# A change to a kernel

A Trainium2 kernel in raw Bass. Each change is traced through the code before it is run; then its result is given, and at the end why.

## The inputs

From the reference program:

~~~python
D_MODEL = 1024
BATCH = 1
SEQ = 256
DEPTH = 2
CHUNK = 64
N_META = 16
A_HEADS = 8
A_HEAD_DIM = 64
A_WIDTH = A_HEADS * A_HEAD_DIM
W_LORA = 64
A_LORA = 64
G_LORA = 128
A_IN = 3 * A_WIDTH + W_LORA + A_LORA + G_LORA
A_SPLITS = [A_WIDTH, 2 * A_WIDTH, 3 * A_WIDTH, 3 * A_WIDTH + W_LORA, 3 * A_WIDTH + W_LORA + A_LORA]
LNX_EPS = 64e-5
B_WIDTH = 512
CONV_WIDTH = 31
C_WIDTH = 512
POOL_WINDOWS = (2, 4, 8, 16)
C_GROUPS = len(POOL_WINDOWS)
C_GROUP_DIM = C_WIDTH // C_GROUPS
N_BRANCH = 3
IN_WIDTH = A_IN + 2 * B_WIDTH + C_WIDTH + N_BRANCH * D_MODEL
IN_SPLITS = [A_IN, A_IN + 2 * B_WIDTH, A_IN + 2 * B_WIDTH + C_WIDTH]
D_FF = 2816
N_EXPERTS = 8
TOP_K = 2
MOE_BLOCK = 256
N_DENSE = (DEPTH + 1) // 2
N_MOE = DEPTH // 2
RMS_EPS = 1e-6
LN_EPS = 1e-5
kernel_name = 'hybrid_stream_encoder_block'
~~~

The reference program's inputs, by name, type and shape:

~~~text
x: float32 [1, 256, 1024]
meta_tokens: float32 [16, 1024]
mix_norm_g: float32 [2, 1024]
w_in: float32 [2, 1024, 6400]
gate_b: float32 [2, 3072]
a_mu: float32 [2, 1792]
a_w0: float32 [2, 512]
a_w2: float32 [2, 64, 512]
a_a0: float32 [2, 512]
a_a2: float32 [2, 64, 512]
a_g2: float32 [2, 128, 512]
a_kk: float32 [2, 512]
a_ka: float32 [2, 512]
a_rk: float32 [2, 8, 64]
a_lnx_w: float32 [2, 512]
a_lnx_b: float32 [2, 512]
b_conv_w: float32 [2, 31, 1, 512]
b_conv_b: float32 [2, 512]
b_ln_g: float32 [2, 512]
b_ln_b: float32 [2, 512]
c_pool_w: float32 [2, 4, 128, 128]
c_scale: float32 [2, 512]
proj_a: float32 [2, 512, 1024]
proj_b: float32 [2, 512, 1024]
proj_c: float32 [2, 512, 1024]
w_out: float32 [2, 1024, 1024]
ffn_norm_g: float32 [2, 1024]
ffn_gate: float32 [1, 1024, 2816]
ffn_up: float32 [1, 1024, 2816]
ffn_down: float32 [1, 2816, 1024]
router_w: float32 [1, 1024, 8]
router_b: float32 [1, 8]
exp_gate: float32 [1, 8, 1024, 2816]
exp_up: float32 [1, 8, 1024, 2816]
exp_down: float32 [1, 8, 2816, 1024]
final_norm_g: float32 [1024]
~~~

## The kernel

This version passes the check below. Parts that the changes do not touch are left out, as marked.

~~~python
from contextlib import ExitStack
import numpy as np
import concourse.bass as bass
from concourse import mybir
F32 = mybir.dt.float32
U8 = mybir.dt.uint8
I32 = mybir.dt.int32
ALU = mybir.AluOpType
ACT = mybir.ActivationFunctionType
AX_X = mybir.AxisListType.X
P = 128
D = 1024
KD = D // P
SEQ = 256
META = 16
T = META + SEQ
DEPTH = 2
HD = 64
NPAIR = 4
AW = NPAIR * P
A_TILES, C_TILES, B_TILES = 14, 4, 8
A_IN = A_TILES * P
TAPS = 31
PADC = 16
F = 2816
FT = F // P
E = 8
SLOTS = 128
PASSES = SEQ // SLOTS
CHUNKS = [(0, META)] + [(META + i * HD, HD) for i in range(SEQ // HD)]
NCH = len(CHUNKS)
RMS_EPS, LN_EPS, LNX_EPS = 1e-6, 1e-5, 64e-5
DECAY = float(np.exp(-0.5))
COLS = dict(gate_b=(0, 24), w0=(24, 4), a0=(28, 4), mix_g=(32, 8), mu=(40, 14), kk=(54, 4), ka=(58, 4), rk=(62, 4),
            lnx_w=(66, 4), lnx_b=(70, 4), conv_b=(74, 4), b_g=(78, 4), b_b=(82, 4), c_scale=(86, 4), ffn_g=(90, 8))
NPAR = 98
CF = dict(ident=(0, 128), head_mean=(128, 128), d_mean=(256, 128), c_mean=(384, 128), strict64=(512, 128),
          incl64=(640, 64), strict16=(704, 32), incl16=(736, 16), inv_win=(752, 64), before=(816, 128),
          ones=(944, 128), slot=(1072, 128), eps=(1200, 3))
NCF = 1203
CU_SCAN = 0
CU_64 = T * NPAIR
CU_16 = CU_64 + 6 * 2 * 128
NCU = CU_16 + 4 * 2 * 32
ARENA = 37632
RING = 11
UNIT = 1024
Z_ORDER = [12, 13, 4, 5, 6, 7, 0, 1, 2, 3, 8, 9, 10, 11] + [22, 23, 24, 25] + list(range(14, 22))
W_IN_UNITS = 26
MIX_UNITS = W_IN_UNITS + 3 * 4 * 3 + 8
FFN_UNITS = 11 * 4 + FT
MOE_UNIT0 = 2 * MIX_UNITS + FFN_UNITS
assert FFN_UNITS % RING == 0
def constants():
    f = np.zeros((P, NCF), np.float32)
    u = np.zeros((P, NCU), np.float32)
    def put(name, a):
        f[:a.shape[0], CF[name][0]:CF[name][0] + a.shape[1]] = a
# ... lines 59 to 75 left out
    put("inv_win", np.tile(np.concatenate([1.0 / np.minimum(np.arange(1, 17), 2 << j) for j in range(4)])[None], (P, 1)))
    put("before", i[:, None] < i[None])
    put("ones", np.ones((P, P)))
    put("slot", np.tile(i[None], (P, 1)))
    put("eps", np.tile(np.array([RMS_EPS, LN_EPS, LNX_EPS])[None], (P, 1)))
    starts = np.ones(T)
    starts[[o for o, _ in CHUNKS]] = 0
    u[:, CU_SCAN:CU_SCAN + NPAIR * T] = np.tile(starts, NPAIR)[None]
    return f, u
def build(nc, x, meta, w_in, lora, g2, pool_w, params, conv_w, proj_a, proj_b, proj_c, w_out,
          ffn_gate, ffn_up, ffn_down, router_w, router_b, exp_gate, exp_up, exp_down, final_g, const_f, const_u, out):
    ctx = ExitStack()
    with ctx:
        def sb(name, cols, dt=F32):
            return ctx.enter_context(nc.sbuf_tensor(name, [P, cols], dt))
        def sem(name):
            return ctx.enter_context(nc.semaphore(name))
        ps = ctx.enter_context(nc.psum_tensor("ps", [P, 8, 512], F32))
        ring = sb("ring", RING * UNIT)
# ... lines 95 to 103 left out
        rout_w = sb("rout_w", KD * E)
        rout_b = sb("rout_b", E)
        arena = sb("arena", ARENA)
        at = [0]
        def take(n):
            v = arena[:, at[0]:at[0] + n]
            at[0] += n
            return v
        hT = take(KD * T).rearrange("p (k t) -> p k t", k=KD)
        nT = take(KD * T).rearrange("p (k t) -> p k t", k=KD)
        mixer_at = at[0]
        merged_flat = take(KD * T)
        merged = merged_flat.rearrange("p (k t) -> p k t", k=KD)
        sq = merged
        pool1 = merged_flat[:, 0:4 * (T + PADC)].rearrange("p (j t) -> p j t", j=4)
        pool2 = merged_flat[:, 4 * (T + PADC):7 * (T + PADC)].rearrange("p (j t) -> p j t", j=3)
        stage = arena[:, at[0]:at[0] + NCU]
        za = take(A_TILES * (T + 1)).rearrange("p (j t) -> p j t", j=A_TILES)
        zr, zk, zv = (za[:, 4 * i:4 * i + 4, 1:T + 1] for i in range(3))
        yA, bonus = zr, zk
        chunk_at = at[0]
        region = take(2 * 4608)
        tmp = [region[:, i * NPAIR * T:(i + 1) * NPAIR * T] for i in range(7)]
        tm = [t.rearrange("p (j t) -> p j t", j=NPAIR) for t in tmp]
        xt = region[:, 0:3 * D].rearrange("p (i d) -> p i d", i=3)
        bd_a, bd_b, bd_k, bd_v, pair_ar = (take(2 * NPAIR * T) for _ in range(5))
        zc = take(NPAIR * (T + PADC)).rearrange("p (j t) -> p j t", j=NPAIR)
        glu = take(NPAIR * (T + TAPS - 1)).rearrange("p (j t) -> p j t", j=NPAIR)
        yB_flat = take(NPAIR * T)
        yB = yB_flat.rearrange("p (j t) -> p j t", j=NPAIR)
        yC = take(NPAIR * T).rearrange("p (j t) -> p j t", j=NPAIR)
        th2 = take(2 * T).rearrange("p (j t) -> p j t", j=2)
        state = take(NPAIR * P).rearrange("p (j v) -> p j v", j=NPAIR)
        chunk_decay = take(NCH * NPAIR).rearrange("p (c j) -> p c j", c=NCH)
        nrm = take(T)
        mixer_end = at[0]
        def cb(b, slot, w, rows, n=1):
            o = b * 4608 + slot * 512
            return region[0:rows, o:o + 4 * w].rearrange("p (j c) -> p j c", j=NPAIR)
        at[0] = mixer_at + KD * T
        hid_flat = take(FT * T)
        hid = hid_flat.rearrange("p (f t) -> p f t", f=FT)
        hid_e = hid_flat[:, 0:FT * SLOTS].rearrange("p (f s) -> p f s", f=FT)
        fth = take(4 * T).rearrange("p (r t) -> p r t", r=4)
        ftm = take(2 * T).rearrange("p (r t) -> p r t", r=2)
        ntok = take(2 * D).rearrange("p (i d) -> p i d", i=2)
        hres = take(2 * D).rearrange("p (i d) -> p i d", i=2)
        xe_flat = take(KD * SLOTS)
        xe = xe_flat.rearrange("p (k s) -> p k s", k=KD)
        ye = take(D)
        pick = take(2 * SLOTS).rearrange("p (i s) -> p i s", i=2)
        pickw = take(2 * SLOTS).rearrange("p (i s) -> p i s", i=2)
        pickT = take(2 * P)
        lg, eq1, eq2, first1, first2, cnt1, lg2, gw, sel, pos0, pos1 = (
            take(2 * E).rearrange("p (i e) -> p i e", i=2) for _ in range(11))
        mx = take(2 * 6).rearrange("p (i c) -> p i c", c=6)
        count_f = take(E)
        count_i = take(E)
        fg = take(D)
        ssq = take(4)
        assert at[0] <= mixer_end, (at[0], mixer_end)
        def c_(name, rows=P):
            return cf[0:rows, CF[name][0]:CF[name][0] + CF[name][1]]
        def p_(l, name, j=None):
            o, w = COLS[name]
            o += l * NPAR
            return par[:, o:o + w] if j is None else par[:, o + j:o + j + 1]
        def wide(ap, n):
            return ap.unsqueeze(2).broadcast_to([ap.shape[0], ap.shape[1], n])
        def block(buf, rows, j, o, n):
            return buf[0:rows, j * 2 * T + 2 * o:j * 2 * T + 2 * o + 2 * n]
        def halves(buf, part, h, o, n, chunks):
            v = buf[part, :].rearrange("p (j c) -> p j c", j=NPAIR)[:, :, 2 * o:2 * o + 2 * n * chunks]
            return v.rearrange("p j (c h n) -> p j c h n", h=2, n=n)[:, :, :, h]
        def cols(v, part, o, n, chunks):
            return v[part, :, o:o + n * chunks].rearrange("p j (c n) -> p j c n", n=n)
        ALLP, LOW, HIGH = slice(0, P), slice(0, HD), slice(HD, P)
        SPANS = [(0, META, 1), (META, HD, NCH - 1)]
# ... lines 182 to 186 left out
        ring_used = sem("ring_used")
# ... lines 188 to 207 left out
        w_prod, w_dve, w_act = sem("w_prod"), sem("w_dve"), sem("w_act")
# ... lines 209 to 218 left out
        hu_ready, hu_gate, hu_taken = sem("hu_ready"), sem("hu_gate"), sem("hu_taken")
        down_ready, down_taken = sem("down_ready"), sem("down_taken")
        tr_ready, tr_taken, res_taken = sem("tr_ready"), sem("tr_taken"), sem("res_taken")
        logit_ready, gap_ready, gap_exp = sem("logit_ready"), sem("gap_ready"), sem("gap_exp")
        sel_ready, pos_ready, route_done = sem("sel_ready"), sem("pos_ready"), sem("route_done")
        pick_ready, gather_ready, gather_taken = sem("pick_ready"), sem("gather_ready"), sem("gather_taken")
        moe_step = sem("moe_step")
        y_ready, y_taken = sem("y_ready"), sem("y_taken")
        scat_ready, scat_taken = sem("scat_ready"), sem("scat_taken")
        fin_sq, fin_done, out_sent = sem("fin_sq"), sem("fin_done"), sem("out_sent")
        CONST_DMAS = 4
        def c0_of(l):
            return 0 if l < DEPTH - 1 else META
        def levels(n):
            return 5 if n == HD else 3
        GROUPS = [[0, 1], [2, 3], [4]]
# ... lines 235 to 253 left out
        ORDER = wkv_schedule()
        prod_at = {key: i + 1 for i, key in enumerate(ORDER)}
        def taker(g):
            return "act" if g in ("TB", "TK", "TV", "TN", "R", "U", "Y") or g[0] == "W" else "dve"
# ... lines 258 to 261 left out
        def wkv_count(l, c, g):
            return l * len(ORDER) + prod_at[(c, g)]
        def taken(eng, l, c, g):
            if taker(g) == "act":
                eng.wait_ge(w_act, l * len(act_at) + act_at[(c, g)])
            else:
                eng.wait_ge(w_dve, l * len(dve_at) + dve_at[(c, g)])
        BANK = {"M1": 0, "M2": 1, "TB": 2, "TK": 3, "TV": 0, "TN": 1, "W": 2, "P": 3, "Q": 0, "R": 1, "U": 2, "Y": 3, "S": 0}
        def kind_of(g):
            return g[0] if g[0] in "WPQ" else g
        def before_in_bank(c, g):
            seq = [k for k in ORDER if k[0] % 2 == c % 2]
            for k in reversed(seq[:seq.index((c, g))]):
                if BANK[kind_of(k[1])] == BANK[kind_of(g)]:
                    return k
            return None
        def mr(b, which, rows):
            at_ = b * 4608 + S_MR * 512 + which * 256
            return region[0:rows, at_:at_ + 2 * rows].rearrange("p (j c) -> p j c", j=NPAIR)
        S_W, S_NT, S_X, S_XT, S_MAK, S_MR, S_V, S_B, S_K = range(9)
        blk = ctx.enter_context(nc.Block())
        @blk.sync
        def _(sp):
            def slot(u):
                return ring[:, (u % RING) * UNIT:(u % RING + 1) * UNIT]
            def unit(u, shape, src, n=0):
                if not isinstance(n, int) or u >= RING:
                    sp.wait_ge(ring_used, u - RING + 1 + n * FFN_UNITS)
                dst = slot(u) if shape is None else slot(u).rearrange("p (k c) -> p k c", k=shape)
                sp.dma_start(dst, src).then_inc(ring_in[u % RING], 16)
            def columns(u, w, c, n=0):
                v = w.rearrange("(k p) c -> p k c", p=P)
                for h in range(2):
                    unit(u + h, 4, v[:, 4 * h:4 * h + 4, c:c + 256], n)
            def swiglu_units(u, wg, wu, wd, n=0):
                for g in range(FT // 2):
                    columns(u, wg, 256 * g, n)
                    columns(u + 2, wu, 256 * g, n)
                    u += 4
                for ft in range(FT):
                    unit(u, None, wd[ft * P:(ft + 1) * P, :], n)
                    u += 1
# ... lines 304 to 318 left out
                    u += FFN_UNITS
            assert u == MOE_UNIT0
            wg, wu, wd = (w.rearrange("a e r c -> (a e) r c") for w in (exp_gate, exp_up, exp_down))
            with sp.Fori(0, E) as e:
                swiglu_units(MOE_UNIT0, *(w[bass.ds(e, 1)].rearrange("a r c -> (a r) c") for w in (wg, wu, wd)), n=e)
            sp.wait_ge(route_done, 1)
            with sp.register("passes") as passes:
                sp.reg_mov(passes, E)
                for q in range(1, PASSES):
                    with sp.Fori(0, E) as e:
                        count = sp.value_load(count_i[0:1, bass.ds(e, 1)].bitcast(I32))
                        with sp.If(count > q * SLOTS):
                            n = sp.snap(passes)
                            swiglu_units(MOE_UNIT0, *(w[bass.ds(e, 1)].rearrange("a r c -> (a r) c") for w in (wg, wu, wd)), n=n)
                            sp.reg_add(passes, passes, 1)
            sp.wait_ge(fin_done, 2)
            for i in range(2):
                sp.dma_start(out[0, i * P:(i + 1) * P, :], ntok[:, i, :]).then_inc(out_sent, 16)
            sp.wait_ge(out_sent, 32)
        @blk.gpsimd
        def _(pool):
# ... lines 340 to 348 left out
            def small(l):
                pool.dma_start(lora_w[:, :], lora[l]).then_inc(small_in, 16)
                pool.dma_start(g2_w[:, :], g2[l]).then_inc(small_in, 16)
                pool.dma_start(pool_wt[:, :].rearrange("p (j d) -> p j d", j=NPAIR),
                               pool_w[l].rearrange("j c d -> c j d")).then_inc(small_in, 16)
# ... lines 354 to 380 left out
        def _(pe):
# ... lines 382 to 384 left out
            def open_unit(u, n=0):
                if isinstance(n, int):
                    pe.wait_ge(ring_in[u % RING], 16 * (u // RING + 1))
                else:
                    pe.wait_ge(ring_in[u % RING], 16 * (u // RING + 1) + n * (16 * (FFN_UNITS // RING)))
                first_of_unit[0] = u > 0
                return ring[:, (u % RING) * UNIT:(u % RING + 1) * UNIT]
            def mmu(*a, **k):
                ins = mm(*a, **k)
                if first_of_unit[0]:
                    ins.then_inc(ring_used, 1)
                first_of_unit[0] = False
                return ins
            def column_pair(u, outs, rhs, n=0):
                for h in range(2):
                    w = open_unit(u + h, n).rearrange("p (k c) -> p k c", k=4)
                    for i, o in enumerate(outs):
                        for k in range(4):
                            last = mmu(o, w[:, k, i * P:(i + 1) * P], rhs(4 * h + k),
                                       start=(h == 0 and k == 0), stop=(h == 1 and k == 3))
                        if h == 1:
                            yield i, last
            def ssq(m, c0):
                pe.wait_ge(sq_done, m + 1)
                for k in range(KD):
                    last = mm(ps[:, 7, 0:T - c0], c_("d_mean"), sq[:, k, c0:T], start=(k == 0), stop=(k == KD - 1))
                last.then_inc(ssq_ready, 1)
# ... lines 412 to 420 left out
            for l in range(DEPTH):
# ... lines 422 to 466 left out
                for c, g in ORDER:
# ... lines 468 to 475 left out
                    X, XT, NT, W = (cb(b, s, rows, rows) for s in (S_X, S_XT, S_NT, S_W))
                    V, B_, K_ = (cb(b, s, P, rows) for s in (S_V, S_B, S_K))
                    MAK = cb(b, S_MAK, rows, rows)
                    MRB, MRK = mr(b, 0, rows), mr(b, 1, rows)
# ... lines 480 to 513 left out
                            last = nc.tensor.transpose(bank[0:rows, j * rows:(j + 1) * rows], W[:, j, :], c_("ident", rows)[:, 0:rows])
# ... lines 515 to 592 left out
                if l == 0:
                    for g in range(FT // 2):
                        b4 = 4 * (g % 2)
                        if g >= 2:
                            pe.wait_ge(hu_taken, 2 * (g - 1))
                        for t, last in column_pair(u, [ps[:, b4, 0:T], ps[:, b4 + 1, 0:T]], lambda k: nT[:, k, :]):
                            pass
                        for t, last in column_pair(u + 2, [ps[:, b4 + 2, 0:T], ps[:, b4 + 3, 0:T]], lambda k: nT[:, k, :]):
                            last.then_inc(hu_ready, 1)
                        u += 4
                    pe.wait_ge(hu_taken, FT)
                    for ft in range(FT):
                        w = open_unit(u)
# ... lines 606 to 609 left out
            N = SEQ
            for i, src in enumerate((nT, hT)):
                for tt in range(2):
                    for h in range(2):
                        for k in range(4):
                            last = nc.tensor.transpose(ps[:, 4 * i + 2 * tt + h, k * P:(k + 1) * P],
                                                       src[:, 4 * h + k, META + tt * P:META + (tt + 1) * P], ident)
                        last.then_inc(tr_ready, 1)
            pe.wait_ge(moe_in, 48)
            pe.wait_ge(tr_taken, 4)
            pe.wait_ge(res_taken, 4)
            for tt in range(2):
                for k in range(KD):
                    last = mm(ps[:, 0, tt * E:(tt + 1) * E], nT[:, k, META + tt * P:META + (tt + 1) * P],
                              rout_w[:, k * E:(k + 1) * E], start=(k == 0), stop=(k == KD - 1))
            last.then_inc(logit_ready, 1)
            pe.wait_ge(sel_ready, 1)
            mm(ps[:, 1, 0:E], c_("before"), sel[:, 0, :], start=True, stop=True)
            mm(ps[:, 1, E:2 * E], c_("ones"), sel[:, 0, :], start=True, stop=False)
            mm(ps[:, 1, E:2 * E], c_("before"), sel[:, 1, :], start=False, stop=True)
            mm(ps[:, 1, 2 * E:3 * E], c_("ones"), sel[:, 0, :], start=True, stop=False)
            mm(ps[:, 1, 2 * E:3 * E], c_("ones"), sel[:, 1, :], start=False, stop=True).then_inc(pos_ready, 1)
            pe.wait_ge(route_done, 1)
            def expert_pass(n):
                pe.wait_ge(pick_ready, n * 1 + 1)
                for tt in range(2):
                    last = nc.tensor.transpose(ps[:, 6, tt * P:(tt + 1) * P], pickw[:, tt, :], ident)
                last.then_inc(gather_ready, 1)
                for h in range(2):
                    for k in range(4):
                        for tt in range(2):
                            last = mm(ps[:, 4 + h, k * P:(k + 1) * P], ntok[:, tt, (4 * h + k) * P:(4 * h + k + 1) * P],
                                      pick[:, tt, :], start=(tt == 0), stop=(tt == 1))
                    last.then_inc(gather_ready, 1)
                pe.wait_ge(gather_taken, n * 3 + 3)
                u = MOE_UNIT0
                for g in range(FT // 2):
                    b2 = 2 * (g % 2)
                    if g >= 2:
                        pe.wait_ge(hu_taken, n * FT + FT + 2 * (g - 1))
                    for t, last in column_pair(u, [ps[:, b2, 0:SLOTS], ps[:, b2 + 1, 0:SLOTS]], lambda k: xe[:, k, :], n):
                        pass
                    for t, last in column_pair(u + 2, [ps[:, b2, SLOTS:2 * SLOTS], ps[:, b2 + 1, SLOTS:2 * SLOTS]], lambda k: xe[:, k, :], n):
                        last.then_inc(hu_ready, 1)
                    u += 4
                for ft in range(FT):
                    if ft in (0, FT - 2):
                        pe.wait_ge(hu_taken, n * FT + FT + (FT - 2 if ft == 0 else FT))
                    w = open_unit(u, n)
                    for h in range(2):
                        last = mmu(ps[:, 6 + h, :], hid_e[:, ft, :], w[:, h * 512:(h + 1) * 512], start=(ft == 0), stop=(ft == FT - 1))
                    u += 1
                last.then_inc(y_ready, 1)
                pe.wait_ge(y_taken, n * 2 + 2)
                for tt in range(2):
                    for h in range(2):
                        mm(ps[:, 4 + 2 * tt + h, :], pickT[:, tt * P:(tt + 1) * P], ye[:, h * 512:(h + 1) * 512],
                           start=True, stop=True).then_inc(scat_ready, 1)
                pe.wait_ge(scat_taken, n * 4 + 4)
            with pe.Fori(0, E) as e:
                expert_pass(e)
# ... lines 671 to 679 left out
        def _(act):
# ... lines 681 to 684 left out
            act.dma_start(cf[:, :], const_f).then_inc(const_in, 16)
            act.dma_start(par[:, :].rearrange("p (l c) -> p l c", l=DEPTH), params.rearrange("l p c -> p l c")).then_inc(const_in, 16)
            act.dma_start(stage, const_u).then_inc(const_in, 16)
            act.dma_start(taps[:, :].rearrange("p (l c) -> p l c", l=DEPTH), conv_w.rearrange("l p c -> p l c")).then_inc(const_in, 16)
            def squares(m, c0):
                act.wait_ge(h_ready, m + 1)
                af(sq[:, :, c0:T], hT[:, :, c0:T], ACT.Square).then_inc(sq_done, 1)
                act.wait_ge(ssq_ready, m + 1)
                af(nrm[:, c0:T], ps[:, 7, 0:T - c0], ACT.Sqrt, bias=eps(0)).then_inc(root_done, 1)
            def eps(i):
                return c_("eps")[:, i:i + 1]
            act.wait_ge(const_in, 16 * CONST_DMAS)
            for l in range(DEPTH):
# ... lines 698 to 764 left out
                for i in range(24):
# ... lines 766 to 777 left out
                    j = 8 * b + i % 8
                    af(th2[:, i % 2, c0:T], ps[:, 2 * (i % 2) + 1, 0:T - c0], ACT.Tanh, scale=0.5, bias=half[:, j:j + 1]).then_inc(gate_done, 1)
                squares(2 * l + 1, c0)
                if l == 0:
                    for ft in range(FT):
                        act.wait_ge(hu_ready, ft + 1)
                        if ft >= 4:
                            act.wait_ge(hu_taken, ft - 3)
                        af(fth[:, ft % 4, :], ps[:, 4 * (ft // 2 % 2) + ft % 2, 0:T], ACT.Tanh, scale=0.5).then_inc(hu_gate, 1)
            for i in range(4):
                act.wait_ge(tr_ready, i + 1)
                af(ntok[:, i // 2, i % 2 * 512:(i % 2 + 1) * 512], ps[:, i, :], ACT.Copy).then_inc(tr_taken, 1)
            act.wait_ge(gap_ready, 1)
            af(mx[:, :, 3], mx[:, :, 2], ACT.Exp).then_inc(gap_exp, 1)
            act.wait_ge(route_done, 1)
            def expert_pass(n):
                act.wait_ge(gather_ready, n * 3 + 1)
                af(pickT, ps[:, 6, 0:2 * P], ACT.Copy).then_inc(gather_taken, 1)
                for h in range(2):
                    act.wait_ge(gather_ready, n * 3 + 2 + h)
                    af(xe[:, 4 * h:4 * h + 4, :], ps[:, 4 + h, :].rearrange("p (k s) -> p k s", k=4), ACT.Copy).then_inc(gather_taken, 1)
                for ft in range(FT):
                    act.wait_ge(hu_ready, n * FT + FT + ft + 1)
                    act.wait_ge(hu_taken, n * FT + FT + ft - 3)
                    af(fth[:, ft % 4, 0:SLOTS], ps[:, 2 * (ft // 2 % 2) + ft % 2, 0:SLOTS], ACT.Tanh, scale=0.5).then_inc(hu_gate, 1)
                act.wait_ge(y_ready, n + 1)
                for h in range(2):
                    af(ye[:, h * 512:(h + 1) * 512], ps[:, 6 + h, :], ACT.Copy).then_inc(y_taken, 1)
            with act.Fori(0, E) as e:
                expert_pass(e)
            with act.register("passes") as passes:
                act.reg_mov(passes, E)
                for q in range(1, PASSES):
                    with act.Fori(0, E) as e:
                        count = act.value_load(count_i[0:1, bass.ds(e, 1)].bitcast(I32))
                        with act.If(count > q * SLOTS):
                            expert_pass(act.snap(passes))
                            act.reg_add(passes, passes, 1)
                act.wait_ge(scat_taken, act.snap(passes) * 4)
            for i in range(2):
                af(xe_flat, hres[:, i, :], ACT.Square, accum_out=ssq[:, i:i + 1]).then_inc(fin_sq, 1)
                act.wait_ge(fin_sq, i + 1)
            for i in range(2):
                af(ssq[:, i:i + 1], ssq[:, i:i + 1], ACT.Sqrt, scale=1.0 / D, bias=eps(0)).then_inc(root_done, 1)
        @blk.vector
        def _(dve):
# ... lines 824 to 827 left out
            def mark(semaphore):
                counts[semaphore.name] = counts.get(semaphore.name, 0) + 1
                latest[:] = [semaphore, counts[semaphore.name]]
            def settle():
                dve.wait_ge(*latest)
            def op(ins):
                steps[0] += 1
                ins.then_inc(dve_step, 1)
                mark(dve_step)
                return steps[0]
            def link(ins):
                dve.wait_ge(dve_step, op(ins))
            def norm(m, g, l, c0):
                dve.wait_ge(root_done, 5 * l + (1 if m % 2 == 0 else 5))
                settle()
                link(v.reciprocal(nrm[:, c0:T], nrm[:, c0:T]))
                settle()
                for k in range(KD):
                    v.scalar_tensor_tensor(nT[:, k, c0:T], hT[:, k, c0:T], p_(l, g, k), nrm[:, c0:T], ALU.mult, ALU.mult).then_inc(n_ready, 1)
                    mark(n_ready)
# ... lines 848 to 856 left out
            for l in range(DEPTH):
# ... lines 858 to 865 left out
                def mix(tiles, scratch):
                    a, n = tiles[0], len(tiles)
                    settle()
                    link(v.tensor_tensor(scratch[:, 0:n, :], za[:, a:a + n, 0:T], za[:, a:a + n, 1:T + 1], ALU.subtract))
                    settle()
                    for i, j in enumerate(tiles):
                        last = v.scalar_tensor_tensor(za[:, j, 1:T + 1], scratch[:, i, :], p_(l, "mu", j), za[:, j, 1:T + 1], ALU.mult, ALU.add)
                        if j != tiles[-1]:
                            op(last)
                    return last
# ... lines 876 to 904 left out
                W_ = T + PADC
# ... lines 906 to 1142 left out
            def first_max(src, m, eq, first):
                settle()
                link(v.tensor_reduce(m, src, AX_X, ALU.max))
                settle()
                link(v.tensor_tensor(eq, src, both(m), ALU.is_equal))
                settle()
                for i in range(2):
                    last = op(v.tensor_tensor_scan(cnt1[:, i, :], c_("ones")[:, 0:E], eq[:, i, :], 0.0, ALU.mult, ALU.add))
                dve.wait_ge(dve_step, last)
                settle()
                link(v.scalar_tensor_tensor(first, cnt1, 1.0, eq, ALU.is_equal, ALU.mult))
# ... lines 1154 to 1191 left out
            def expert_pass(e, n, pos):
                for tt in range(2):
                    v.tensor_scalar(pick[:, tt, :], c_("slot"), pos[:, tt, bass.ds(e, 1)], None, ALU.is_equal)
                for tt in range(2):
                    last = v.tensor_scalar(pickw[:, tt, :], c_("slot"), pos[:, tt, bass.ds(e, 1)], gw[:, tt, bass.ds(e, 1)], ALU.is_equal, ALU.mult)
                last.then_inc(pick_ready, 1)
                for ft in range(FT):
                    b2 = 2 * (ft // 2 % 2) + ft % 2
                    dve.wait_ge(hu_gate, n * FT + FT + ft + 1)
                    dve.wait_ge(hu_taken, n * FT + FT + ft)
                    v.scalar_tensor_tensor(ftm[:, ft % 2, 0:SLOTS], fth[:, ft % 4, 0:SLOTS], 1.0, ps[:, b2, 0:SLOTS], ALU.add, ALU.mult).then_inc(moe_step, 1)
                    dve.wait_ge(moe_step, n * FT + ft + 1)
                    v.scalar_tensor_tensor(hid_e[:, ft, :], ftm[:, ft % 2, 0:SLOTS], 0.5, ps[:, b2, SLOTS:2 * SLOTS], ALU.mult, ALU.mult).then_inc(hu_taken, 1)
                for tt in range(2):
                    for h in range(2):
                        dve.wait_ge(scat_ready, n * 4 + 2 * tt + h + 1)
                        part = hres[:, tt, h * 512:(h + 1) * 512]
                        v.tensor_tensor(part, part, ps[:, 4 + 2 * tt + h, :], ALU.add).then_inc(scat_taken, 1)
                dve.wait_ge(scat_taken, n * 4 + 4)
            with dve.Fori(0, E) as e:
                expert_pass(e, e, pos0)
# ... lines 1213 to 1220 left out
            for i in range(2):
                dve.wait_ge(root_done, 5 * DEPTH + 1 + i)
                link(v.reciprocal(ssq[:, i:i + 1], ssq[:, i:i + 1]))
                v.scalar_tensor_tensor(ntok[:, i, :], hres[:, i, :], ssq[:, i:i + 1], fg, ALU.mult, ALU.mult).then_inc(fin_done, 1)
def kernel(**inputs):
    import concourse.bacc as bacc
    from concourse.bass_utils import run_bass_kernel_spmd
    a = {k: np.asarray(v) for k, v in inputs.items()}
    def channels(v):
        return np.transpose(v.reshape(DEPTH, -1, P), (0, 2, 1))
# ... lines 1231 to 1244 left out
    for name, v in arrays.items():
        given[f"in_{name}"] = np.ascontiguousarray(v)
        args.append(nc.dram_tensor(f"in_{name}", v.shape, mybir.dt.from_np(v.dtype), kind="ExternalInput").ap())
    args.append(nc.dram_tensor("out_0", (1, SEQ, D), F32, kind="ExternalOutput").ap())
# ... lines 1249 to 1252 left out
~~~

## The check

Each version is built for the chip and then run in the instruction-level simulator with its race detector on. The run must end, and the outputs must be finite and agree with the reference within bounds. A version can fail by a data race, a semaphore race, a deadlock, NaN or inf, wrong values, a read of memory that it has not written, or a refusal by the build. The simulator fills memory that was never written with NaN and refuses most reads of bytes that still belong to an earlier tile.

## Change 1, to the kernel above

~~~diff
--- before.py
+++ after.py
@@ -3,6 +3,7 @@
 import concourse.bass as bass
 from concourse import mybir
 F32 = mybir.dt.float32
+F32R = mybir.dt.float32r
 U8 = mybir.dt.uint8
 I32 = mybir.dt.int32
 ALU = mybir.AluOpType
@@ -27,6 +28,8 @@
 E = 8
 SLOTS = 128
 PASSES = SEQ // SLOTS
+FG = F // 256
+SPLITS = 3
 CHUNKS = [(0, META)] + [(META + i * HD, HD) for i in range(SEQ // HD)]
 NCH = len(CHUNKS)
 RMS_EPS, LN_EPS, LNX_EPS = 1e-6, 1e-5, 64e-5
@@ -42,8 +45,10 @@
 CU_64 = T * NPAIR
 CU_16 = CU_64 + 6 * 2 * 128
 NCU = CU_16 + 4 * 2 * 32
-ARENA = 37632
-RING = 11
+ARENA = 33088
+RING = 6
+ERING = 22
+EARLY = 8
 UNIT = 1024
 Z_ORDER = [12, 13, 4, 5, 6, 7, 0, 1, 2, 3, 8, 9, 10, 11] + [22, 23, 24, 25] + list(range(14, 22))
 W_IN_UNITS = 26
@@ -104,6 +109,7 @@
         rout_w = sb("rout_w", KD * E)
         rout_b = sb("rout_b", E)
         arena = sb("arena", ARENA)
+        split = sb("split", SPLITS * 2 * UNIT + 2 * KD * SLOTS + 2 * 2 * 256, F32R)
         at = [0]
         def take(n):
             v = arena[:, at[0]:at[0] + n]
@@ -112,11 +118,6 @@
         hT = take(KD * T).rearrange("p (k t) -> p k t", k=KD)
         nT = take(KD * T).rearrange("p (k t) -> p k t", k=KD)
         mixer_at = at[0]
-        merged_flat = take(KD * T)
-        merged = merged_flat.rearrange("p (k t) -> p k t", k=KD)
-        sq = merged
-        pool1 = merged_flat[:, 0:4 * (T + PADC)].rearrange("p (j t) -> p j t", j=4)
-        pool2 = merged_flat[:, 4 * (T + PADC):7 * (T + PADC)].rearrange("p (j t) -> p j t", j=3)
         stage = arena[:, at[0]:at[0] + NCU]
         za = take(A_TILES * (T + 1)).rearrange("p (j t) -> p j t", j=A_TILES)
         zr, zk, zv = (za[:, 4 * i:4 * i + 4, 1:T + 1] for i in range(3))
@@ -125,13 +126,17 @@
         region = take(2 * 4608)
         tmp = [region[:, i * NPAIR * T:(i + 1) * NPAIR * T] for i in range(7)]
         tm = [t.rearrange("p (j t) -> p j t", j=NPAIR) for t in tmp]
+        merged = region[:, 5 * NPAIR * T:7 * NPAIR * T].rearrange("p (k t) -> p k t", k=KD)
         xt = region[:, 0:3 * D].rearrange("p (i d) -> p i d", i=3)
         bd_a, bd_b, bd_k, bd_v, pair_ar = (take(2 * NPAIR * T) for _ in range(5))
+        sq = pair_ar.rearrange("p (k t) -> p k t", k=KD)
+        pool1 = pair_ar[:, 0:4 * (T + PADC)].rearrange("p (j t) -> p j t", j=4)
+        pool2 = pair_ar[:, 4 * (T + PADC):7 * (T + PADC)].rearrange("p (j t) -> p j t", j=3)
         zc = take(NPAIR * (T + PADC)).rearrange("p (j t) -> p j t", j=NPAIR)
         glu = take(NPAIR * (T + TAPS - 1)).rearrange("p (j t) -> p j t", j=NPAIR)
         yB_flat = take(NPAIR * T)
         yB = yB_flat.rearrange("p (j t) -> p j t", j=NPAIR)
-        yC = take(NPAIR * T).rearrange("p (j t) -> p j t", j=NPAIR)
+        yC = zc[:, :, PADC:]
         th2 = take(2 * T).rearrange("p (j t) -> p j t", j=2)
         state = take(NPAIR * P).rearrange("p (j v) -> p j v", j=NPAIR)
         chunk_decay = take(NCH * NPAIR).rearrange("p (c j) -> p c j", c=NCH)
@@ -140,16 +145,27 @@
         def cb(b, slot, w, rows, n=1):
             o = b * 4608 + slot * 512
             return region[0:rows, o:o + 4 * w].rearrange("p (j c) -> p j c", j=NPAIR)
-        at[0] = mixer_at + KD * T
+        at[0] = mixer_at
         hid_flat = take(FT * T)
         hid = hid_flat.rearrange("p (f t) -> p f t", f=FT)
-        hid_e = hid_flat[:, 0:FT * SLOTS].rearrange("p (f s) -> p f s", f=FT)
         fth = take(4 * T).rearrange("p (r t) -> p r t", r=4)
         ftm = take(2 * T).rearrange("p (r t) -> p r t", r=2)
+        assert at[0] <= mixer_end
+        bd_at = chunk_at + 2 * 4608
+        tail_at = bd_at + 5 * 2 * NPAIR * T
+        eslots = [arena[:, bd_at + i * UNIT:bd_at + (i + 1) * UNIT] for i in range(EARLY)]
+        eslots += [ring[:, u % RING * UNIT:(u % RING + 1) * UNIT] for u in range(MOE_UNIT0, MOE_UNIT0 + RING)]
+        for i in range(2 * KD * T // UNIT):
+            eslots.append(arena[:, i * UNIT:(i + 1) * UNIT])
+        for i in range((mixer_end - tail_at) // UNIT):
+            eslots.append(arena[:, tail_at + i * UNIT:tail_at + (i + 1) * UNIT])
+        assert EARLY * UNIT <= 4 * 2 * NPAIR * T and len(eslots) >= ERING, len(eslots)
+        at[0] = mixer_at
+        hid_t = take(F)
+        eth = take(2 * 256).rearrange("p (r c) -> p r c", r=2)
+        etm = take(2 * 256).rearrange("p (r c) -> p r c", r=2)
         ntok = take(2 * D).rearrange("p (i d) -> p i d", i=2)
         hres = take(2 * D).rearrange("p (i d) -> p i d", i=2)
-        xe_flat = take(KD * SLOTS)
-        xe = xe_flat.rearrange("p (k s) -> p k s", k=KD)
         ye = take(D)
         pick = take(2 * SLOTS).rearrange("p (i s) -> p i s", i=2)
         pickw = take(2 * SLOTS).rearrange("p (i s) -> p i s", i=2)
@@ -157,11 +173,18 @@
         lg, eq1, eq2, first1, first2, cnt1, lg2, gw, sel, pos0, pos1 = (
             take(2 * E).rearrange("p (i e) -> p i e", i=2) for _ in range(11))
         mx = take(2 * 6).rearrange("p (i c) -> p i c", c=6)
-        count_f = take(E)
         count_i = take(E)
         fg = take(D)
         ssq = take(4)
-        assert at[0] <= mixer_end, (at[0], mixer_end)
+        assert at[0] <= bd_at, (at[0], bd_at)
+        if len(eslots) < ERING:
+            eslots.append(arena[:, at[0]:at[0] + UNIT])
+        def parts(o, n, buffers):
+            return [[split[:, o + (2 * b + i) * n:o + (2 * b + i + 1) * n] for i in range(2)] for b in range(buffers)]
+        wsplit = parts(0, UNIT, SPLITS)
+        xe_s = parts(SPLITS * 2 * UNIT, KD * SLOTS, 1)[0]
+        hid_s = parts(SPLITS * 2 * UNIT + 2 * KD * SLOTS, 256, 2)
+        YBANK = {(0, 0): 4, (1, 0): 5, (0, 1): 2, (1, 1): 3}
         def c_(name, rows=P):
             return cf[0:rows, CF[name][0]:CF[name][0] + CF[name][1]]
         def p_(l, name, j=None):
@@ -223,6 +246,12 @@
         sel_ready, pos_ready, route_done = sem("sel_ready"), sem("pos_ready"), sem("route_done")
         pick_ready, gather_ready, gather_taken = sem("pick_ready"), sem("gather_ready"), sem("gather_taken")
         moe_step = sem("moe_step")
+        ering_in = [sem(f"ering_in{i}") for i in range(ERING)]
+        w_hi = sem("w_hi")
+        split_used = sem("split_used")
+        egate_tanh, ehid_done = sem("egate_tanh"), sem("ehid_done")
+        ehid_tr, ehid_hi, ehid_lo = sem("ehid_tr"), sem("ehid_hi"), sem("ehid_lo")
+        xe_lo_done = sem("xe_lo_done")
         y_ready, y_taken = sem("y_ready"), sem("y_taken")
         scat_ready, scat_taken = sem("scat_ready"), sem("scat_taken")
         fin_sq, fin_done, out_sent = sem("fin_sq"), sem("fin_done"), sem("out_sent")
@@ -319,8 +348,32 @@
                     u += FFN_UNITS
             assert u == MOE_UNIT0
             wg, wu, wd = (w.rearrange("a e r c -> (a e) r c") for w in (exp_gate, exp_up, exp_down))
-            with sp.Fori(0, E) as e:
-                swiglu_units(MOE_UNIT0, *(w[bass.ds(e, 1)].rearrange("a r c -> (a r) c") for w in (wg, wu, wd)), n=e)
+            def expert_units(e, n, first, last):
+                g_, u_, d_ = (w[bass.ds(e, 1)].rearrange("a r c -> (a r) c") for w in (wg, wu, wd))
+                gv, uv = (w.rearrange("(k p) c -> p k c", p=P) for w in (g_, u_))
+                for i in range(first, last):
+                    if not isinstance(n, int) or i >= ERING:
+                        sp.wait_ge(ring_used, MOE_UNIT0 + i - ERING + 1 + n * FFN_UNITS)
+                    elif i < EARLY:
+                        sp.wait_ge(w_prod, DEPTH * len(ORDER))
+                    elif i < EARLY + RING:
+                        sp.wait_ge(ring_used, MOE_UNIT0 + (i - EARLY) - RING + 1)
+                    else:
+                        sp.wait_ge(tr_ready, 8)
+                        sp.wait_ge(logit_ready, 1)
+                    dst = eslots[i % ERING]
+                    if i < 4 * FG:
+                        g, r_ = divmod(i, 4)
+                        v, h = ((gv, uv)[r_ // 2], r_ % 2)
+                        sp.dma_start(dst.rearrange("p (k c) -> p k c", k=4), v[:, 4 * h:4 * h + 4, 256 * g:256 * g + 256]).then_inc(ering_in[i % ERING], 16)
+                    else:
+                        ft = i - 4 * FG
+                        sp.dma_start(dst, d_[ft * P:(ft + 1) * P, :]).then_inc(ering_in[i % ERING], 16)
+            expert_units(0, 0, 0, ERING)
+            with sp.Fori(0, E - 1) as e:
+                expert_units(e, e, ERING, FFN_UNITS)
+                expert_units(e + 1, e + 1, 0, ERING)
+            expert_units(E - 1, E - 1, ERING, FFN_UNITS)
             sp.wait_ge(route_done, 1)
             with sp.register("passes") as passes:
                 sp.reg_mov(passes, E)
@@ -328,8 +381,7 @@
                     with sp.Fori(0, E) as e:
                         count = sp.value_load(count_i[0:1, bass.ds(e, 1)].bitcast(I32))
                         with sp.If(count > q * SLOTS):
-                            n = sp.snap(passes)
-                            swiglu_units(MOE_UNIT0, *(w[bass.ds(e, 1)].rearrange("a r c -> (a r) c") for w in (wg, wu, wd)), n=n)
+                            expert_units(e, sp.snap(passes), 0, FFN_UNITS)
                             sp.reg_add(passes, passes, 1)
             sp.wait_ge(fin_done, 2)
             for i in range(2):
@@ -614,6 +666,10 @@
                         for k in range(4):
                             last = nc.tensor.transpose(ps[:, 4 * i + 2 * tt + h, k * P:(k + 1) * P],
                                                        src[:, 4 * h + k, META + tt * P:META + (tt + 1) * P], ident)
+                            if (i, tt, h, k) == (0, 0, 0, 0):
+                                last.then_inc(ring_used, 1)
+                            if (i, tt, h, k) == (0, 0, 0, 1):
+                                last.then_inc(split_used, SPLITS)
                         last.then_inc(tr_ready, 1)
             pe.wait_ge(moe_in, 48)
             pe.wait_ge(tr_taken, 4)
@@ -631,7 +687,7 @@
             mm(ps[:, 1, 2 * E:3 * E], c_("ones"), sel[:, 1, :], start=False, stop=True).then_inc(pos_ready, 1)
             pe.wait_ge(route_done, 1)
             def expert_pass(n):
-                pe.wait_ge(pick_ready, n * 1 + 1)
+                pe.wait_ge(pick_ready, n + 1)
                 for tt in range(2):
                     last = nc.tensor.transpose(ps[:, 6, tt * P:(tt + 1) * P], pickw[:, tt, :], ident)
                 last.then_inc(gather_ready, 1)
@@ -641,29 +697,53 @@
                             last = mm(ps[:, 4 + h, k * P:(k + 1) * P], ntok[:, tt, (4 * h + k) * P:(4 * h + k + 1) * P],
                                       pick[:, tt, :], start=(tt == 0), stop=(tt == 1))
                     last.then_inc(gather_ready, 1)
-                pe.wait_ge(gather_taken, n * 3 + 3)
-                u = MOE_UNIT0
-                for g in range(FT // 2):
-                    b2 = 2 * (g % 2)
-                    if g >= 2:
-                        pe.wait_ge(hu_taken, n * FT + FT + 2 * (g - 1))
-                    for t, last in column_pair(u, [ps[:, b2, 0:SLOTS], ps[:, b2 + 1, 0:SLOTS]], lambda k: xe[:, k, :], n):
-                        pass
-                    for t, last in column_pair(u + 2, [ps[:, b2, SLOTS:2 * SLOTS], ps[:, b2 + 1, SLOTS:2 * SLOTS]], lambda k: xe[:, k, :], n):
-                        last.then_inc(hu_ready, 1)
-                    u += 4
+                xh, xl = xe_s
+                def split_unit(i):
+                    pe.wait_ge(ring_used, n * FFN_UNITS + MOE_UNIT0 + i + 1)
+                    return wsplit[i % SPLITS]
+                def hid_transpose(d):
+                    pe.wait_ge(ehid_done, n * FG + d + 1)
+                    if d >= 2:
+                        pe.wait_ge(ehid_lo, n * FG + d - 1)
+                    for t in range(2):
+                        last = nc.tensor.transpose(ps[:, 2 + d % 2, t * P:(t + 1) * P], hid_t[:, (2 * d + t) * P:(2 * d + t + 1) * P], ident)
+                    last.then_inc(ehid_tr, 1)
+                for i in range(4 * FG):
+                    g, (m, h) = i // 4, divmod(i % 4, 2)
+                    if i == 4 * (FG - 1):
+                        hid_transpose(0)
+                    if i % 4 == 0 and g >= 2:
+                        pe.wait_ge(ehid_done, n * FG + g - 1)
+                    wh, wl = split_unit(i)
+                    if i < 2:
+                        pe.wait_ge(xe_lo_done, n * 2 + 1 + h)
+                    dst = ps[:, 4 * m + g % 2, 0:256]
+                    for k in range(4):
+                        x_, c = slice((4 * h + k) * SLOTS, (4 * h + k + 1) * SLOTS), slice(k * 256, (k + 1) * 256)
+                        mm(dst, xh[:, x_], wh[:, c], start=(h == 0 and k == 0), stop=False)
+                        mm(dst, xh[:, x_], wl[:, c], start=False, stop=False)
+                        last = mm(dst, xl[:, x_], wh[:, c], start=False, stop=(h == 1 and k == 3))
+                    last.then_inc(split_used, 1)
                 for ft in range(FT):
-                    if ft in (0, FT - 2):
-                        pe.wait_ge(hu_taken, n * FT + FT + (FT - 2 if ft == 0 else FT))
-                    w = open_unit(u, n)
+                    d = ft // 2
+                    if ft % 2 == 0:
+                        if d + 1 < FG:
+                            hid_transpose(d + 1)
+                        pe.wait_ge(ehid_lo, n * FG + d + 1)
+                    if ft == 0:
+                        pe.wait_ge(gather_taken, n * 3 + 1)
+                    wh, wl = split_unit(4 * FG + ft)
+                    hh, hl = (v[:, ft % 2 * P:(ft % 2 + 1) * P] for v in hid_s[d % 2])
                     for h in range(2):
-                        last = mmu(ps[:, 6 + h, :], hid_e[:, ft, :], w[:, h * 512:(h + 1) * 512], start=(ft == 0), stop=(ft == FT - 1))
-                    u += 1
-                last.then_inc(y_ready, 1)
-                pe.wait_ge(y_taken, n * 2 + 2)
-                for tt in range(2):
-                    for h in range(2):
-                        mm(ps[:, 4 + 2 * tt + h, :], pickT[:, tt * P:(tt + 1) * P], ye[:, h * 512:(h + 1) * 512],
+                        c = slice(h * 512, (h + 1) * 512)
+                        mm(ps[:, 6 + h, :], hh, wh[:, c], start=(ft == 0), stop=False)
+                        mm(ps[:, 6 + h, :], hh, wl[:, c], start=False, stop=False)
+                        last = mm(ps[:, 6 + h, :], hl, wh[:, c], start=False, stop=(ft == FT - 1))
+                    last.then_inc(split_used, 1)
+                for h in range(2):
+                    pe.wait_ge(y_taken, n * 2 + h + 1)
+                    for tt in range(2):
+                        mm(ps[:, YBANK[tt, h], :], pickT[:, tt * P:(tt + 1) * P], ye[:, h * 512:(h + 1) * 512],
                            start=True, stop=True).then_inc(scat_ready, 1)
                 pe.wait_ge(scat_taken, n * 4 + 4)
             with pe.Fori(0, E) as e:
@@ -791,16 +871,26 @@
             af(mx[:, :, 3], mx[:, :, 2], ACT.Exp).then_inc(gap_exp, 1)
             act.wait_ge(route_done, 1)
             def expert_pass(n):
+                def w_round(i):
+                    act.wait_ge(split_used, n * FFN_UNITS + i + 1)
+                    act.wait_ge(ering_in[i % ERING], 16 * (i // ERING + 1) + n * (16 * (FFN_UNITS // ERING)))
+                    af(wsplit[i % SPLITS][0], eslots[i % ERING], ACT.Copy).then_inc(w_hi, 1)
+                w_round(0)
                 act.wait_ge(gather_ready, n * 3 + 1)
                 af(pickT, ps[:, 6, 0:2 * P], ACT.Copy).then_inc(gather_taken, 1)
                 for h in range(2):
                     act.wait_ge(gather_ready, n * 3 + 2 + h)
-                    af(xe[:, 4 * h:4 * h + 4, :], ps[:, 4 + h, :].rearrange("p (k s) -> p k s", k=4), ACT.Copy).then_inc(gather_taken, 1)
-                for ft in range(FT):
-                    act.wait_ge(hu_ready, n * FT + FT + ft + 1)
-                    act.wait_ge(hu_taken, n * FT + FT + ft - 3)
-                    af(fth[:, ft % 4, 0:SLOTS], ps[:, 2 * (ft // 2 % 2) + ft % 2, 0:SLOTS], ACT.Tanh, scale=0.5).then_inc(hu_gate, 1)
-                act.wait_ge(y_ready, n + 1)
+                    af(xe_s[0][:, h * 512:(h + 1) * 512], ps[:, 4 + h, :], ACT.Copy).then_inc(gather_taken, 1)
+                for i in range(1, FFN_UNITS):
+                    g, d = (i - 4) // 4, (i - (4 * FG - 2)) // 2
+                    if i % 4 == 0 and g < FG:
+                        act.wait_ge(split_used, n * FFN_UNITS + SPLITS + 4 * g + 2)
+                        af(eth[:, g % 2, :], ps[:, g % 2, 0:256], ACT.Tanh, scale=0.5).then_inc(egate_tanh, 1)
+                    w_round(i)
+                    if i >= 4 * FG - 2 and i % 2 == 0:
+                        act.wait_ge(ehid_tr, n * FG + d + 1)
+                        af(hid_s[d % 2][0], ps[:, 2 + d % 2, 0:256], ACT.Copy).then_inc(ehid_hi, 1)
+                act.wait_ge(split_used, n * FFN_UNITS + SPLITS + FFN_UNITS)
                 for h in range(2):
                     af(ye[:, h * 512:(h + 1) * 512], ps[:, 6 + h, :], ACT.Copy).then_inc(y_taken, 1)
             with act.Fori(0, E) as e:
@@ -815,7 +905,7 @@
                             act.reg_add(passes, passes, 1)
                 act.wait_ge(scat_taken, act.snap(passes) * 4)
             for i in range(2):
-                af(xe_flat, hres[:, i, :], ACT.Square, accum_out=ssq[:, i:i + 1]).then_inc(fin_sq, 1)
+                af(ye, hres[:, i, :], ACT.Square, accum_out=ssq[:, i:i + 1]).then_inc(fin_sq, 1)
                 act.wait_ge(fin_sq, i + 1)
             for i in range(2):
                 af(ssq[:, i:i + 1], ssq[:, i:i + 1], ACT.Sqrt, scale=1.0 / D, bias=eps(0)).then_inc(root_done, 1)
@@ -1195,18 +1285,34 @@
                 for tt in range(2):
                     last = v.tensor_scalar(pickw[:, tt, :], c_("slot"), pos[:, tt, bass.ds(e, 1)], gw[:, tt, bass.ds(e, 1)], ALU.is_equal, ALU.mult)
                 last.then_inc(pick_ready, 1)
-                for ft in range(FT):
-                    b2 = 2 * (ft // 2 % 2) + ft % 2
-                    dve.wait_ge(hu_gate, n * FT + FT + ft + 1)
-                    dve.wait_ge(hu_taken, n * FT + FT + ft)
-                    v.scalar_tensor_tensor(ftm[:, ft % 2, 0:SLOTS], fth[:, ft % 4, 0:SLOTS], 1.0, ps[:, b2, 0:SLOTS], ALU.add, ALU.mult).then_inc(moe_step, 1)
-                    dve.wait_ge(moe_step, n * FT + ft + 1)
-                    v.scalar_tensor_tensor(hid_e[:, ft, :], ftm[:, ft % 2, 0:SLOTS], 0.5, ps[:, b2, SLOTS:2 * SLOTS], ALU.mult, ALU.mult).then_inc(hu_taken, 1)
-                for tt in range(2):
-                    for h in range(2):
-                        dve.wait_ge(scat_ready, n * 4 + 2 * tt + h + 1)
+                def w_rest(i):
+                    hi, lo = wsplit[i % SPLITS]
+                    dve.wait_ge(w_hi, n * FFN_UNITS + i + 1)
+                    v.tensor_tensor(lo, eslots[i % ERING], hi.bitcast(F32), ALU.subtract).then_inc(ring_used, 1)
+                w_rest(0)
+                for h in range(2):
+                    dve.wait_ge(gather_taken, n * 3 + 2 + h)
+                    c = slice(h * 512, (h + 1) * 512)
+                    v.tensor_tensor(xe_s[1][:, c], ps[:, 4 + h, :], xe_s[0][:, c].bitcast(F32), ALU.subtract).then_inc(xe_lo_done, 1)
+                for i in range(1, FFN_UNITS):
+                    g, d = (i - 4) // 4, (i - (4 * FG - 2)) // 2
+                    if i % 4 == 0 and g < FG:
+                        dve.wait_ge(egate_tanh, n * FG + g + 1)
+                        v.scalar_tensor_tensor(etm[:, g % 2, :], eth[:, g % 2, :], 1.0, ps[:, g % 2, 0:256], ALU.add, ALU.mult).then_inc(moe_step, 1)
+                    if i % 4 == 2 and i >= 4 and g < FG:
+                        dve.wait_ge(moe_step, n * FG + g + 1)
+                        dve.wait_ge(split_used, n * FFN_UNITS + SPLITS + 4 * g + 4)
+                        v.scalar_tensor_tensor(hid_t[:, g * 256:(g + 1) * 256], etm[:, g % 2, :], 0.5, ps[:, 4 + g % 2, 0:256],
+                                               ALU.mult, ALU.mult).then_inc(ehid_done, 1)
+                    w_rest(i)
+                    if i >= 4 * FG - 2 and i % 2 == 0:
+                        dve.wait_ge(ehid_hi, n * FG + d + 1)
+                        v.tensor_tensor(hid_s[d % 2][1], ps[:, 2 + d % 2, 0:256], hid_s[d % 2][0].bitcast(F32), ALU.subtract).then_inc(ehid_lo, 1)
+                for h in range(2):
+                    for tt in range(2):
+                        dve.wait_ge(scat_ready, n * 4 + 2 * h + tt + 1)
                         part = hres[:, tt, h * 512:(h + 1) * 512]
-                        v.tensor_tensor(part, part, ps[:, 4 + 2 * tt + h, :], ALU.add).then_inc(scat_taken, 1)
+                        v.tensor_tensor(part, part, ps[:, YBANK[tt, h], :], ALU.add).then_inc(scat_taken, 1)
                 dve.wait_ge(scat_taken, n * 4 + 4)
             with dve.Fori(0, E) as e:
                 expert_pass(e, e, pos0)
~~~

### Trace

1. The hunks in order.
 - Constants: `F32R`, `FG = F // 256`, `SPLITS = 3`, `ARENA = 33088`, `RING = 6`, `ERING = 22`, `EARLY = 8`.
 - Allocation: new tensor `split`. `merged` moves into `region`, `sq`/`pool1`/`pool2` into `pair_ar`, and `yC` into `zc`. `hid`, `ntok`, `hres` and the rest start at `mixer_at`. `eslots`, `wsplit`, `xe_s`, `hid_s` and `YBANK` are new; `xe`, `hid_e` and `count_f` go.
 - Semaphores: 22 `ering_in`, `w_hi`, `split_used`, `egate_tanh`, `ehid_done`, `ehid_tr`, `ehid_hi`, `ehid_lo`, `xe_lo_done`.
 - sync: `expert_units` feeds `eslots`, with expert e+1 prefetched.
 - tensor: two increments on the first transposes; an expert pass with three products per weight, banks 0, 1, 4, 5 for gate/up, 2, 3 for hidden transposes, 6, 7 for y, then `YBANK`.
 - scalar: `w_round`, tanh, hidden high parts; final Square writes `ye`.
 - vector: `w_rest`, low parts, `etm`, `hid_t`, scatter adds.

2. Space. `split` has 6144 + 2048 + 1024 = 9216 words. The ring loses 5 * 1024 = 5120 and the arena 4544, together 9664. The sum falls by 448 words per partition, so growth is no issue.

3. Arena offsets. `hT` and `nT` take 2176 each, so `mixer_at` = 4352. `za` (3822) ends at 8174 and `region` at 17390 = `bd_at`. The five 2176 buffers end at 28270 = `tail_at`. Then come `zc` 29422, `glu` 30630, `yB` 31718, `th2` 32262, `state` 32774, `chunk_decay` 32794 and `nrm` 33066. That is under 33088. The expert buffers run 4352 + 2816 + 512 + 512 + 2048 + 2048 + 1024 + 768 + 176 + 12 + 8 + 1024 + 4 = 15304, under 17390. `pool1` and `pool2` need 2016 of 2176 words.

4. `eslots`: 8 at 17390..25582 (below `pair_ar` at 26094), 6 ring slots, 4352 // 1024 = 4 over `hT`/`nT`, and 4796 // 1024 = 4 in the tail. That gives 22, as `ERING` needs. `FFN_UNITS` = 44 + 22 = 66, divisible by 6 and by 22. `MOE_UNIT0` = 2 * 70 + 66 = 206.

5. Does the first fill overwrite live ring slots? For i = 13, the wait is `ring_used` >= 206 + 5 - 6 + 1 = 206. PE increments on the first matmul of unit u > 0, giving 205 by unit 205. The added `last.then_inc(ring_used, 1)` on the first transpose gives 206, behind all of unit 205's matmuls, which complete in program order. This closes. For i = 14 and up, `tr_ready` 8 and `logit_ready` 1 cover the last PE reads of `hT` and `nT`.
 Whether the omitted merge lines and the omitted load of `fg` are compatible with the moved buffers cannot be read here. The same holds for any omitted use of `count_f`.

6. Later fills. i = 22 at n = 0 waits for `ring_used` 206 + 22 - 22 + 1 = 207, which is `w_rest(0)`. That subtraction waits `w_hi` >= 1, so ACT's read of the slot is also over. At n = 1, i = 0 the wait is 206 - 21 + 66 = 251, which is `w_rest(44)`, and 44 % 22 = 0. The slots match. `ering_in[0]` must reach 16 for i = 0, 48 for i = 44 and 64 for n = 1, i = 0, as three fills per pass give.

7. `wsplit`. The transpose adds 3 to `split_used`. The Trainium skill's overview says compute semaphores increment by 1, while the printed API takes an amount. Whether 3 is refused cannot be settled from these lines; it remains a small build risk. By count, `w_round(3)` waits 4, i.e. unit 0 consumed; `w_round(65)` waits 66, i.e. unit 62 consumed. At n = 1, i = 0 the wait is 67, unit 63, whose buffer is 0 as well. The counts agree.

8. Gate and up. Tanh(g) is at i = 4g + 4 and waits `split_used` 3 + 4g + 2, meaning both gate units are done. `w_round(4g+4)` would need unit 4g + 1 too, so no extra cycle arises. `etm(g)` is at the same i. `hid_t` for g is written at i = 4g + 6, from 6 to 46, after unit 4g + 3. PE at i = 4g waits `ehid_done` >= g - 1, so banks g % 2 and 4 + g % 2 have been read, and `eth[g % 2]` is free. For g = 2, DVE supplies that at i = 6, while PE's unit 8 needs `w_rest(8)` later. That is free of a cycle.

9. The gather. Banks 4 and 5 are read by ACT, then by DVE after `gather_taken` 2 and 3. PE waits `xe_lo_done` 1 at i = 0 and 2 at i = 1, before up writes bank 4 at i = 2. Bank 6 is protected by `gather_taken` n * 3 + 1 at ft = 0. These close.

10. Hidden transposes: how many per pass, and how many does ACT expect? PE runs `hid_transpose(0)` at i = 40, then inside the down loop:
 `if ft % 2 == 0: if d + 1 < FG: hid_transpose(d + 1)`
 ft = 0 gives d = 1, ft = 2 gives d = 2, and ft = 18 gives d = 10. At ft = 20, d + 1 = 11 is not below 11, so none is issued. The total is 11, each with `last.then_inc(ehid_tr, 1)`; after pass 0 `ehid_tr` is at most 11.
 ACT has `for i in range(1, FFN_UNITS)`, `d = (i - (4 * FG - 2)) // 2`, and
 `if i >= 4 * FG - 2 and i % 2 == 0: act.wait_ge(ehid_tr, n * FG + d + 1)`.
 With 4 * FG - 2 = 42: i = 42 is d = 0, waiting 1; i = 44 is d = 1, waiting 2; i = 62 is d = 10, waiting 11. Then i = 64 is still in the range up to 65, is even, and gives d = 11, waiting `ehid_tr` >= 12.

11. Can anything supply the twelfth? Nothing in the printed expert pass does except `hid_transpose`, and the next pass's `hid_transpose(0)` lies behind PE's present pass. To finish it, PE needs unit 65: `pe.wait_ge(ring_used, n * FFN_UNITS + MOE_UNIT0 + i + 1)` is 272. That increment is DVE's `w_rest(65)`, which waits `w_hi` >= 66. The 66th `w_hi` is ACT's `w_round(65)`, issued after the blocked wait at i = 64. DVE itself reaches i = 64 and waits `ehid_hi` >= 12, also unmet. The cycle closes: ACT waits on PE, PE on DVE, DVE on ACT.

12. Is that point reached? i = 42 gets its transpose from PE's i = 40. `hid_transpose(1)` needs `ehid_done` 2, long past. `hid_transpose(2)` needs `ehid_lo` 1, from DVE at i = 42. ACT's d = 2 at i = 46 needs PE through unit 45, whose parts are already made. For `hid_transpose(10)` the needs are `ehid_done` 11 (DVE at i = 46) and `ehid_lo` 9 (i = 58). The chain runs to i = 62 and `w_round(64)`, then stops. No data-dependent branch guards it, as the first eight passes are unconditional.

13. Remaining places, briefly. The scatter uses banks 4, 5, 2, 3 with order h then tt on both engines, and `scat_ready` n * 4 + 2h + tt + 1 matches. PE waits `y_taken` n * 2 + h + 1 for each half of `ye`. The F32R operands of the split products are written as F32R by ACT and DVE.

14. Weighing. The stop in expert pass 0 is certain on every schedule and rests on printed lines only. The omitted users of moved buffers and the increment of 3 are merely possible faults, though they would be met earlier. The forecast is a deadlock at ACT's i = 64, waiting for a twelfth hidden transpose that is never issued.

Verdict before the run: it deadlocks (chance of passing: 2 in 100).

### Result

The version deadlocked.

~~~text
DeadlockException: Deadlock detected!
simulate(): machine quiescent with 35 timeline(s) still parked — deadlock:
  core 0 I-11251: parked on SemWait { wait: SyncWait { sync_type: semaphore, id: 206, ant_name: Some("ehid_hi"), wait_mode: sem_ge_reg, wait_value: None, wait_reg: Some("DVE_tmp_11248") }, receive_overhead_ns: 7 }
  core 0 I-11750: parked on SemWait { wait: SyncWait { sync_type: semaphore, id: 96, ant_name: Some("barrier_Pool_Activation_PE_DVE_SP_gather"), wait_mode: sem_ge_imm, wait_value: Some(4), wait_reg: None }, receive_overhead_ns: 8 }
  core 0 I-11798: parked on SemWait { wait: SyncWait { sync_type: semaphore, id: 110, ant_name: Some("ring_used"), wait_mode: sem_ge_reg, wait_value: None, wait_reg: Some("SP_tmp_961") }, receive_overhead_ns: 0 }
  core 0 I-6225: parked on SemWait { wait: SyncWait { sync_type: semaphore, id: 110, ant_name: Some("ring_used"), wait_mode: sem_ge_reg, wait_value: None, wait_reg: Some("PE_tmp_6222") }, receive_overhead_ns: 29 }
[cut]
~~~

## Trying a fix

Step 10 found this. The `ehid_hi` park is DVE at i = 64; PE's `ring_used` park is step 11's unit 65. ACT's `ehid_tr` wait is not in the cut message. Both consumers need `d < FG`, since only 11 transposes exist per pass.

~~~diff
--- before.py
+++ after.py
@@ -888,5 +888,5 @@
                         af(eth[:, g % 2, :], ps[:, g % 2, 0:256], ACT.Tanh, scale=0.5).then_inc(egate_tanh, 1)
                     w_round(i)
-                    if i >= 4 * FG - 2 and i % 2 == 0:
+                    if i >= 4 * FG - 2 and i % 2 == 0 and d < FG:
                         act.wait_ge(ehid_tr, n * FG + d + 1)
                         af(hid_s[d % 2][0], ps[:, 2 + d % 2, 0:256], ACT.Copy).then_inc(ehid_hi, 1)
@@ -1306,5 +1306,5 @@
                                                ALU.mult, ALU.mult).then_inc(ehid_done, 1)
                     w_rest(i)
-                    if i >= 4 * FG - 2 and i % 2 == 0:
+                    if i >= 4 * FG - 2 and i % 2 == 0 and d < FG:
                         dve.wait_ge(ehid_hi, n * FG + d + 1)
                         v.tensor_tensor(hid_s[d % 2][1], ps[:, 2 + d % 2, 0:256], hid_s[d % 2][0].bitcast(F32), ALU.subtract).then_inc(ehid_lo, 1)
~~~

Both engines now handle d = 0 to 10, so `ehid_tr`, `ehid_hi` and `ehid_lo` each advance by 11 per pass, matching `n * FG`. At i = 64 ACT goes on to `w_round(65)`, which frees DVE and PE. No space is added. Later passes, printed reuse of banks and buffers included, recount cleanly. What remains is a fault the stop hid, likely wrong values from left-out users of the moved buffers; passing is the likelier outcome. Chance of passing: 84 in 100.

The patched version passed the check.

The run confirms that bounding the rounds ends the deadlock, and that the layout and counts hold in the simulator; the patched version was not run on a chip. The patch cures the fault: both surplus rounds go, and no other wait is dropped. It adds no order and gives up no overlap or part of the change. The forecast's doubt about left-out users of the moved buffers was a guess, marked likely; no such fault showed.

## Why change 1 failed

The rule comes from the code: each wait must have a matching increment that is not queued behind the waiter. Before the change, ACT and DVE each ran `for ft in range(FT)`, 22 rounds, against PE's two `hu_ready` increments in each of 11 groups, so no round lacked its producer. A chip would hang too, since no increment exists to break the cycle; that is settled by the code, not run on a chip.

The trace in hindsight. Steps 10 and 11 decided it, and both hold. The open doubt of step 7 about `last.then_inc(split_used, SPLITS)` is settled for the build and the simulator, since the failing version was built and ran into the expert pass. Step 5 rested on left-out lines and said so; the patched version keeps the moved buffers and passed, so its doubts are settled as far as this check goes. Step 14 says that faults in left-out users of those buffers would be met earlier. That fits a race or a refused build, but wrong values would show only when the outputs are compared, after the run has ended.

To carry over. When a software-pipelined side task is spread over a loop by a shifted index, count its rounds per pass on every engine, the last trip included, and compare them with the producer's increments. One surplus wait placed ahead of work the producer needs stops the kernel.
